# A change to a kernel

A Trainium2 kernel in raw Bass. Each change is traced through the code before it is run; then its result is given, and at the end why.

## The inputs

From the reference program:

~~~python
D_MODEL = 1024
BATCH = 1
SEQ = 256
DEPTH = 1
N_HEADS_ATTN = 8
HEAD_DIM = 64
ATTN_WIDTH = N_HEADS_ATTN * HEAD_DIM
IDX_HEADS = 8
IDX_DIM = 32
TOPK_MAX = 256
Q_BLOCK = 128
CONV_WIDTH = D_MODEL - ATTN_WIDTH
CONV_GROUPS = 8
CONV_K = 3
MIX_WIDTH = ATTN_WIDTH + CONV_WIDTH
ROPE_THETA = 500000.0
ROPE_DIM = HEAD_DIM // 4
D_FF = ((-(-8 * D_MODEL // 3)) + 255) // 256 * 256
DEEPNORM_ALPHA = (2.0 * DEPTH) ** 0.25
DEEPNORM_BETA = (8.0 * DEPTH) ** -0.25
EPS = 1e-5
NEG_INF = -1e30
IN_SPLITS = (ATTN_WIDTH, HEAD_DIM, HEAD_DIM, IDX_HEADS * IDX_DIM, IDX_DIM, IDX_HEADS,
             CONV_WIDTH, CONV_WIDTH, CONV_WIDTH)
IN_COLS = sum(IN_SPLITS)
DEPTH_2 = 2
N_MIXERS = 4
N_PER_MIXER = tuple((DEPTH_2 - m + N_MIXERS - 1) // N_MIXERS for m in range(N_MIXERS))
PLE_DIM = 256
ROPE_THETA_2 = 10000.0
EPS_2 = 1e-6
D_FF_2 = (-((-8 * D_MODEL) // 3) + 255) // 256 * 256
GLA_HEADS = 4
GLA_DK = D_MODEL // 2
GLA_DV = D_MODEL
GLA_HK = GLA_DK // GLA_HEADS
def setup_inputs(seed=0):
    out = dict(first_inputs(seed))
    for name, value in second_inputs(seed + 1).items():
        if name != "x":
            out[name + "_2"] = value
    return out
def setup_inputs(seed=0):
    import zlib
    import numpy as np
    out = dict(_drawn_inputs(seed))
    spreads = {}
    factors = {'ple_norm_2': 5.684,
     'gla_b_gate_f_2': 8.0,
     'gla_b_gate_b_2': 8.0,
     'diff_g_q_2': 3.644,
     'diff_g_k_2': 3.703,
     'diff_lam_q1_2': 2.864,
     'diff_lam_k1_2': 5.567,
     'diff_lam_k2_2': 6.176,
     'diff_g_sub_2': 2.796}
    for name, (base, spread) in spreads.items():
        noise = np.random.default_rng([zlib.crc32(name.encode()), seed]).standard_normal(out[name].shape)
        drawn = base * np.exp(spread * noise) if base else spread * noise
        out[name] = jnp.asarray(drawn.astype(out[name].dtype))
    for name, factor in factors.items():
        out[name] = (out[name] * factor).astype(out[name].dtype)
    return out
~~~

## The kernel

This version passes the check below. Parts that the changes do not touch are left out, as marked.

~~~python
from contextlib import ExitStack
import numpy as np
import concourse.bass as bass
from concourse import mybir
F32 = mybir.dt.float32
F32R = mybir.dt.float32r
ALU = mybir.AluOpType
ACT = mybir.ActivationFunctionType
AX = mybir.AxisListType.X
P = 128
T = 256
D = 1024
# ... lines 13 to 47 left out
COL_C, NC = column_of(CONSTS)
def shape_constants():
    out = np.zeros((P, NC), np.float32)
    def put(name, a):
        out[:, COL_C[name]:COL_C[name] + a.shape[1]] = a
# ... lines 53 to 56 left out
    for tag, width, half, theta in (("q", HD, 8, 500000.0), ("i", ID, 8, 500000.0), ("d", HD, 32, 10000.0)):
        rot = np.zeros((P, P))
        cos, sin = np.ones((P, T)), np.zeros((P, T))
# ... lines 60 to 81 left out
def plan():
# ... lines 83 to 103 left out
    for ph in phases:
        ph.s0, ph.j0, ph.tile0, ph.used0 = len(slabs), used["split"] // 4, tile, used[ph.by]
        if ph.slot is None:
# ... lines 107 to 123 left out
class At:
    def __init__(self, i, it=None, b=None):
        self.i, self.it, self.b = i, it, b
        self.parity = i % 2 if it is None else (1 + b) % 2
    def of(self, values):
        if self.it is None:
# ... lines 130 to 132 left out
    def lin(self, base, per):
        return base + self.i * per if self.it is None else self.it * (2 * per) + (base + (1 + self.b) * per)
# ... lines 135 to 181 left out
def build(nc, a, out):
    ctx = ExitStack()
    with ctx:
# ... lines 185 to 189 left out
        def sb(name, words, dt=F32, at=None):
            o = taken[0] if at is None else at
            if at is None:
# ... lines 193 to 199 left out
        const = sb("const", NC)
        ones = sb("ones", P)
# ... lines 202 to 215 left out
        res = sb("res", KT * T)
# ... lines 217 to 270 left out
        G = [ctx.enter_context(nc.psum_tensor(f"gemm{i}", [P, 512], F32)) for i in range(4)]
# ... lines 272 to 277 left out
        res_in, mod_set = sem("res_in"), sem("mod_set")
# ... lines 279 to 286 left out
        act_step, dve_step, pool_step = sem("act_step"), sem("dve_step"), sem("pool_step")
# ... lines 288 to 320 left out
        def C(name, n=P):
            return const[:, COL_C[name]:COL_C[name] + n]
# ... lines 323 to 330 left out
        def bc(ap, n):
            w = ap.shape[1]
# ... lines 333 to 401 left out
        def follow(ph, at):
            if at.it is not None:
# ... lines 404 to 410 left out
        def _(sp):
            sp.dma_start(rows_c[0:KT, :], a["c"][0].rearrange("(r n) -> r n", n=P)).then_inc(c_in, 16)
            sp.dma_start(ident, a["shape_constants"][:, 0:P]).then_inc(c_in, 16)
            for ph in PHASES:
# ... lines 415 to 425 left out
                def load(at, ph=ph):
                    slot = (ph.slot + at.parity) % 2
                    if ph.free[0 if at.it is not None else at.i] is not None:
                        by = {f[0] for f in (ph.free[1:] if at.it is not None else [ph.free[at.i]])}
# ... lines 430 to 440 left out
        def _(pool):
            me = Steps(pool, pool_step)
            me.did(pool.memset(ones[:, :], 1.0), set_zero)
# ... lines 444 to 456 left out
            pool.wait_ge(res_in, 4)
            pool.wait_ge(mod_set, 1)
            for t in range(KT):
                me.did(pool.tensor_scalar(tl(om, t), tl(res, t), mod[:, 8 + t:9 + t], mod[:, t:t + 1],
# ... lines 461 to 552 left out
            def late_tiles(n):
                pool.wait_ge(sd_ready, (5, 6)[n])
                for t in (4, 6):
                    me.did(pool.tensor_tensor(v3(tl(res, t, 2), 2), v3(tl(res, t, 2), 2), bc(rstd[:, 0:T], 2),
# ... lines 557 to 592 left out
        def _(act):
# ... lines 594 to 598 left out
            for rows, spec in ((rows_a, ROWS_A), (rows_b, ROWS_B)):
                n = 0
                for name, k in spec:
                    ap = a[name]
                    flat_ap = ap.rearrange(" ".join("abc"[:len(ap.shape)]) + " -> (" + " ".join("abc"[:len(ap.shape)]) + ")")
# ... lines 604 to 611 left out
            for n, bank in enumerate((X[0], X[1], X[2], G[1])):
                me.next(setup_t)
                me.did(act.activation(tl(res, n, w=512), bank[:, :], ACT.Copy), res_in)
            act.wait_ge(early_in[1], 16)
            act.dma_start(const[:, P:NC], a["shape_constants"][:, P:NC]).then_inc(const_in, 16)
# ... lines 617 to 625 left out
            def ahead(ph, at, q):
                nxt = follow(ph, at)
                if nxt is None:
# ... lines 629 to 632 left out
            def high_and_square(m, o, a0, src, hi, slots, parity):
# ... lines 634 to 636 left out
                act.activation(tl(slots, parity), tl(res, m), ACT.Square).then_inc(sq_ready, 1)
# ... lines 638 to 641 left out
            def prep(order=range(KT), free=None, squares=False, then=None, hi=ohi):
                if free:
                    wait(act, tile_done, free)
                for t in order:
# ... lines 646 to 649 left out
                    if squares:
                        me.did(act.activation(tl(sq, t), tl(res, t), ACT.Square), sq_ready)
# ... lines 652 to 675 left out
            me.again(res_in)
            for t in range(KT):
                me.did(act.activation(tl(ohi, t), tl(res, t), ACT.Identity, bias=mod[:, t:t + 1],
# ... lines 679 to 745 left out
            def layer_norm(n, squares):
                for t in range(0, KT, 2):
                    me.next(centered)
                    me.did(act.activation(tl(sq, t, 2), tl(res, t, 2), ACT.Square), sq_ready)
# ... lines 750 to 752 left out
                for t in range(KT + 1):
                    if t < KT:
                        me.did(act.activation(tl(res, t), tl(res, t), ACT.Identity, bias=b[:, t:t + 1],
                                              scale=g[:, t:t + 1]), res_ready)
                    if squares and t:
                        me.again(res_ready, less=int(t < KT))
                        me.did(act.activation(tl(sq, t - 1), tl(res, t - 1), ACT.Square), sq_ready)
# ... lines 760 to 792 left out
            for d in range(2):
# ... lines 794 to 796 left out
                me.did(act.activation(g_b[d][:, :], g_b[d][:, :], ACT.Ln, bias=ones[:, 0:1]), lg_ready)
# ... lines 798 to 897 left out
        def _(dve):
# ... lines 899 to 905 left out
            def gemm(name, one=None, after=None):
                ph = PH[name]
                def body(at):
                    for t in range(ph.tiles):
                        nxt = follow(ph, at)
                        if nxt is not None:
# ... lines 912 to 921 left out
            def prep(make, order=range(KT), free=None, hi=ohi, lo=olo):
# ... lines 923 to 928 left out
                for t in order:
                    me.did(make(t), om_ready)
                    if last is not None:
# ... lines 932 to 970 left out
            me.did(dve.tensor_scalar(res[:, :], res[:, :], ALPHA, None, ALU.mult))
# ... lines 972 to 1101 left out
            def residual(tiles, gate=None):
                def one(at, t, bank):
                    m = at.lin(t, tiles)
                    if gate is None:
                        ins = dve.tensor_tensor(tl(res, m), bank[:, 0:T], tl(res, m), ALU.add)
                    else:
                        g = mod[:, gate + m:gate + m + 1] if isinstance(m, int) else mod[:, bass.ds(m + gate, 1)]
                        ins = dve.scalar_tensor_tensor(tl(res, m), bank[:, 0:T], g, tl(res, m), ALU.mult, ALU.add)
# ... lines 1110 to 1115 left out
            def layer_norm(n):
# ... lines 1117 to 1119 left out
                for t in range(0, KT, 2):
                    me.did(dve.tensor_tensor(v3(tl(res, t, 2), 2), v3(tl(res, t, 2), 2), bc(mean[:, :], 2),
# ... lines 1122 to 1124 left out
                def scaled_tiles(t):
                    if t in (0, 2):
                        me.link(dve.tensor_tensor(v3(tl(res, t, 2), 2), v3(tl(res, t, 2), 2), bc(rstd[:, 0:T], 2),
# ... lines 1128 to 1131 left out
                def make(t):
                    scaled_tiles(t)
                    return dve.tensor_scalar(tl(om, t), tl(res, t), g[:, t:t + 1], b[:, t:t + 1], ALU.mult, ALU.add)
# ... lines 1135 to 1137 left out
            def out_gemm(name, row):
# ... lines 1139 to 1142 left out
                def after(at, t):
# ... lines 1144 to 1146 left out
                    me.did(dve.tensor_scalar(tl(om_next, m % 2), tl(res, m), B("norm_ffn_2", row + m), None, ALU.mult),
# ... lines 1148 to 1152 left out
            def ffn(k):
# ... lines 1154 to 1168 left out
                def early(at, t):
# ... lines 1170 to 1173 left out
                    dve.tensor_scalar(tl(om, m), tl(res, m), gain, None, ALU.mult).then_inc(om_ready, 1)
# ... lines 1175 to 1180 left out
            def ple(k):
# ... lines 1182 to 1186 left out
                def add(t):
                    me.next(ple_prod)
                    ins = dve.tensor_tensor(tl(res, t), tl(res, t), tl(prod, t % 2), ALU.add)
# ... lines 1190 to 1193 left out
                    me.did(dve.tensor_scalar(tl(om, t), tl(res, t), B("norm_mix_2", KT + t), None, ALU.mult), om_ready)
# ... lines 1195 to 1214 left out
            def scaled(buf, ready, k=None):
                def one(at, t, bank):
                    m = 4 * at.i + t
                    if k is None:
# ... lines 1219 to 1362 left out
        def _(pe):
            banks = Banks(pe)
            me = Steps(pe, None)
            def three(dst, st_hi, st_lo, mv_hi, mv_lo, start, stop_):
                pe.matmul(dst, st_hi, mv_hi, start=start, stop=False)
                pe.matmul(dst, st_hi, mv_lo, start=False, stop=False)
                return pe.matmul(dst, st_lo, mv_hi, start=False, stop=stop_)
            def slab_view(ph, buf, shape):
                if shape == "gate_up":
                    return buf[:, :].rearrange("p (k g n) -> p k g n", k=KT, g=2)
                k = {"down": FT, "ple": 2}.get(shape, KT)
                return buf[:, 0:ph.cols].rearrange("p (k n) -> p k n", k=k)
            def gemm(name, freed, shape="plain", olo_from=None, order=range(KT), after=None, before=None,
                     operand=(ohi, olo)):
                ph = PH[name]
                base = banks.n.get(freed.name, 0) if freed is not None else 0
                def body(at):
                    if before:
                        before(at)
                    hslot = (ph.j0 + at.parity) % 2
                    hi, lo = (slab_view(ph, b[hslot], shape) for b in (whi, wlo))
                    pe.wait_ge(lo_ready, at.lin(4 * (ph.j0 + 1), 4))
                    first = isinstance(at.i, int) and at.i == 0
                    for t in range(ph.tiles):
                        bank, n = bank_of(ph, at, t)
                        if shape == "gate_up":
                            by = gate_in if t % 2 == 0 else up_in
                            if first:
                                banks.claim(bank, by)
                            else:
                                wait(pe, by, at.lin(FT * int(name[-1]) + t // 2 - 1, 2))
                        elif shape == "down" and not first:
                            wait(pe, freed, at.lin(base - 1, 1))
                        else:
                            banks.claim(bank, freed)
                        if shape == "gate_up":
                            w = lambda v, k: v[:, k, t % 2, (t // 2) * P:(t // 2 + 1) * P]
                        elif ph.tiles == 1:
                            w = lambda v, k: v[:, k, :]
                        else:
                            w = lambda v, k: v[:, k, t * P:(t + 1) * P]
                        ks = {"down": range(FT), "ple": range(2)}.get(shape, order)
                        layer = int(name[-1]) - 1 if shape == "ple" else 0
                        for n_, k in enumerate(ks):
                            if first and t == 0 and olo_from is not None:
                                pe.wait_ge(olo_ready, olo_from + n_ + 1)
                            if first and shape == "down":
                                pe.wait_ge(actlo_ready, FT * int(name[-1]) + k + 1)
                            if shape == "token":
                                st = [tl(b, k)[:, t * P:(t + 1) * P] for b in operand]
                                ins = three(bank[:, 0:n], *st, hi[:, k, :], lo[:, k, :], n_ == 0, n_ == len(ks) - 1)
                            else:
                                src = {"down": (acthi, actlo), "ple": (p_hi, p_lo)}.get(shape, operand)
                                mv = [tl(b, k + 2 * layer) for b in src]
                                ins = three(bank[:, 0:T], w(hi, k), w(lo, k), *mv, n_ == 0, n_ == len(ks) - 1)
                        ins.then_inc(tile_done, 1)
                        if after:
                            after(at, t)
                    if first and shape == "down":
                        banks.settle(G[1])
                rounds(pe, ph, body)
                if shape == "gate_up":
                    end = FT * (int(name[-1]) + 1)
                    for t in range(4):
                        banks.skip(G[t], gate_in if t % 2 == 0 else up_in, end)
                if shape == "down":
                    banks.skip(G[0], freed, base + ph.n)
                    banks.skip(G[1], freed, base + ph.n)
            def stats(tok=False):
                banks.claim(X[0], sd_ready)
                me.next(squares_summed)
                me.seen(sq_ready, KT)
                ins = pe.matmul(X[0][:, 0:T], ones[:, :], sq_sum[:, :], start=True, stop=True)
                for tt in range(TT if tok else 0):
                    ins = pe.matmul(X[0][:, T + tt:T + tt + 1], sq_sum[:, tt * P:(tt + 1) * P], ones[:, 0:1],
                                    start=True, stop=True, skip_group_check=True)
                ins.then_inc(stat_done, 1)
            def group_stats(groups, mat, buf, ready_banks):
                for n, g in enumerate(groups):
                    bank = ready_banks[n % len(ready_banks)]
                    banks.claim(bank, sd_ready)
# ... lines 1444 to 1452 stand in the diff
                for m in range(4):
                    o = 512 * mod_half(i) + P * m
                    ins = pe.matmul(X[3][:, 4 * i + m:4 * i + m + 1], macc[:, o:o + P], ones[:, 0:1],
                                    start=True, stop=True, skip_group_check=True)
                ins.then_inc(mod_done, 1)
            pe.wait_ge(c_in, 32)
            banks.claim(X[3], c_ready)
            pe.transpose(X[3][:, 48:56], rows_c[0:KT, :], ident[0:KT, 0:KT]).then_inc(c_ready_t, 1)
            pe.wait_ge(set_zero, 3)
            banks.claim(X[3], mod_read)
            pe.wait_ge(params_in, 16 * (len(ROWS_A) + len(ROWS_B) + 4))
            banks.claim(G[0], dve_read)
            pe.transpose(G[0][:, 0:NA], rows_a[0:NA, :], ident[0:NA, 0:NA])
            pe.transpose(G[0][:, P:P + NB], rows_b[0:NB, :], ident[0:NB, 0:NB]).then_inc(setup_t, 1)
            for i in range(3):
                modulation(i)
            pe.wait_ge(x_in, 16)
            for n, bank in enumerate((X[0], X[1], X[2], G[1])):
                banks.claim(bank, res_in)
                for k in range(2):
                    for tt in range(TT):
                        ins = pe.transpose(bank[:, k * T + tt * P:k * T + (tt + 1) * P],
# ... lines 1475 to 1480 stand in the diff
            pe.wait_ge(p_in, 16)
            for layer in range(2):
                bank = X[1 + layer]
                banks.claim(bank, dve_read)
                for k in range(2):
                    for tt in range(TT):
                        o = layer * 512 + tt * 256 + k * P
                        ins = pe.transpose(bank[:, k * T + tt * P:k * T + (tt + 1) * P], pin[:, o:o + P], ident)
                ins.then_inc(setup_t, 1)
            gemm("in_idx", rope_src)
            def rotate(r):
                bank = X[(0, 1, 2, 0)[r]]
                banks.claim(bank, rot_read)
                pe.wait_ge(rope_src, (2, 4, 8, 8)[r])
                if r == 2:
                    pe.matmul(bank[:, 0:T], C("rot_q"), tl(rope_in, 4), start=True, stop=True)
                    ins = pe.matmul(bank[:, T:2 * T], C("rot_i"), tl(rope_in, 7), start=True, stop=True)
                else:
                    ins = pe.matmul(bank[:, :], C("rot_i" if r == 3 else "rot_q"), tl(rope_in, (0, 2, None, 5)[r], 2),
                                    start=True, stop=True)
                ins.then_inc(rot_done, 1)
            rotate(0)
            rotate(1)
            gemm("in_v", v_src, shape="token")
            rotate(2)
            rotate(3)
            gemm("in_gc", gc_ready)
            modulation(4)
            pe.wait_ge(roped, 4)
            for h in range(IH):
                banks.claim(G[h % 4], relu_done)
                rows = slice(ID * (h % 4), ID * (h % 4) + ID)
                q, kk = tl(rope_out, 5 + h // 4), tl(rope_out, 7)
                pe.matmul(G[h % 4][:, 0:P], q[rows, 0:P], kk[rows, 0:P], start=True, stop=True)
                pe.matmul(G[h % 4][:, P:3 * P], q[rows, P:2 * P], kk[rows, :], start=True,
                          stop=True).then_inc(idx_done, 1)
            gemm("in_hc", dve_read)
            keep_warm(X[1], 3)
            modulation(5)
            keep_warm(X[1], 4)
            gemm("in_gb", mixed_ready)
            group_stats((2, 3), C("blk"), mix_sq, X[0:2])
            def scores(i):
                banks.claim(G[i % 2], score_read)
                rows = slice(HD * (i % 2), HD * (i % 2) + HD)
                q, kk = tl(rope_out, i // 2), tl(rope_out, 4)
                pe.matmul(G[i % 2][:, 0:P], q[rows, 0:P], kk[rows, 0:P], start=True, stop=True)
                pe.matmul(G[i % 2][:, P:3 * P], q[rows, P:2 * P], kk[rows, :], start=True,
                          stop=True).then_inc(score_done, 1)
            scores(0)
            for i in range(NH + 2):
                if i + 1 < NH:
                    scores(i + 1)
                for n in MOD_TAKEN.get(i, ()):
                    modulation(n)
                if 1 <= i <= NH:
                    bank, lg = G[2 + (i - 1) % 2], tl(logit, (i - 1) % 2, w=384)
                    banks.claim(bank, pt_ready)
                    me.next(prob_ready)
                    for n in range(3):
                        ins = pe.transpose(bank[:, n * P:(n + 1) * P], lg[:, n * P:(n + 1) * P], ident)
                    ins.then_inc(trans_done, 1)
                if i >= 2:
                    h = i - 2
                    bank, pt = X[h // 2 % 2], tl(prob_t, h % 2, w=384)
                    if h % 2 == 0:
                        banks.claim(bank, mixed_ready)
                    me.next(pt_ready)
                    rows = slice(HD * (h % 2), HD * (h % 2) + HD)
                    pe.matmul(bank[rows, 0:T], vtok[:, 0:HD], pt[:, 0:T], start=True, stop=False,
                              skip_group_check=True)
                    pe.matmul(bank[rows, P:T], vtok[:, 72:72 + HD], pt[:, T:T + P], start=False, stop=True,
                              skip_group_check=True).then_inc(pv_done, 1)
            def next_operand():
                OPERANDS[0] += KT
                return OPERANDS[0]
            def mean_sums(tiles):
                for t in tiles:
                    if t == 0:
                        banks.claim(X[0], mean_ready)
                    pe.wait_ge(dve_read, STREAM[0] + t + 1)
                    ins = pe.matmul(X[0][:, 0:T], ones[:, :], tl(res, t), start=(t == 0), stop=(t == KT - 1))
                    if t == KT - 1:
                        ins.then_inc(mean_done, 1)
            def layer_norm():
                mean_sums(range(KT - 1, KT))
                banks.claim(X[1], sd_ready)
                keep_warm(X[2], 2)
                for t in range(KT):
                    if t % 2 == 0:
                        me.next(sq_ready)
                    ins = pe.matmul(X[1][:, 0:T], ones[:, :], tl(sq, t), start=(t == 0), stop=(t == KT - 1))
# ... lines 1573 to 1576 left out
            keep_warm(X[2], 3)
            gemm("out0", dve_read, olo_from=8, order=(4, 5, 6, 7, 0, 1, 2, 3),
                 after=lambda at, t: mean_sums([4 * at.i + t - 1]) if 4 * at.i + t else None)
            def ffn(k, stat):
                def after(at, t):
                    if stat and t == 0 and at.it is None and at.i == 0:
                        stats()
                gemm(f"gate_up{k}", gate_in, shape="gate_up", olo_from=next_operand(), after=after)
                STREAM[0] = banks.n[dve_read.name]
                def before(at):
                    if k == 0 and at.it is None and at.i == KT - 1:
                        mean_sums(range(KT - 2))
                gemm(f"down{k}", dve_read, shape="down", before=before,
                     after=lambda at, t: mean_sums([KT - 2]) if k == 0 and at.it is None and at.i == KT - 1 else None)
            def ple(k):
                start = next_operand()
                gemm(f"ple_proj{k}", pp_ready, shape="ple")
# ... lines 1594 to 1596 left out
            keep_warm(X[2], 4)
            ffn(0, False)
            layer_norm()
            keep_warm(X[2], 4)
# ... lines 1601 to 1610 left out
            gemm("gla_q", dve_read, after=lambda at, t: (keep_warm(X[2], 4), stats(tok=True)) if t == 0 else None)
# ... lines 1612 to 1622 left out
            gemm("gla_v", v_ready, shape="token")
            keep_warm(X[2], 5)
# ... lines 1625 to 1679 left out
            for h in range(GH):
# ... lines 1681 to 1683 left out
                for e in range(2):
                    ins = pe.matmul(G[h // 2][:, (h % 2) * T:(h % 2 + 1) * T], ones[:, :], tl(g_sq, 2 * h + e),
# ... lines 1686 to 1689 left out
            keep_warm(X[2], 2)
# ... lines 1691 to 1716 left out
            gemm("diff_v", v_ready, shape="token", operand=(dhi, xlo), after=lambda at, t: partners(6 + t) if at.i == 0 else None)
# ... lines 1718 to 1731 left out
            for i in range(NH + 2):
# ... lines 1733 to 1743 left out
                if i == NH + 1:
                    group_stats((0, 1), ones[:, :], d_nsq, G[0:2])
# ... lines 1746 to 1753 left out
            group_stats((2, 3), ones[:, :], d_nsq, G[2:4])
            start = next_operand()
            keep_warm(X[2], 4)
# ... lines 1757 to 1760 left out
            for n in range(4):
                tt, half = n // 2, n % 2
                banks.claim(G[n], out_read)
                for k in range(4):
                    ins = pe.transpose(G[n][:, k * P:(k + 1) * P], tl(res, 4 * half + k)[:, tt * P:(tt + 1) * P], ident)
# ... lines 1766 to 1771 left out
def kernel(**inputs):
# ... lines 1773 to 1777 left out
    a = {n[3:]: nc.dram_tensor(n, v.shape, F32, kind="ExternalInput").ap() for n, v in arrays.items()}
# ... lines 1779 to 1782 left out
~~~

## The check

Each version is built for the chip and then run in the instruction-level simulator with its race detector on. The run must end, and the outputs must be finite and agree with the reference within bounds. A version can fail by a data race, a semaphore race, a deadlock, NaN or inf, wrong values, a read of memory that it has not written, or a refusal by the build. The simulator fills memory that was never written with NaN and refuses most reads of bytes that still belong to an earlier tile.

## Change 1, to the kernel above

~~~diff
--- before.py
+++ after.py
@@ -1444,9 +1444,10 @@
                     me.next(sq_ready)
                     pe.matmul(bank[:, :], mat, tl(buf, 2 * g, 2), start=True, stop=True).then_inc(stat_done, 1)
             def keep_warm(bank, n, moving=None):
+                moving = const[:, 0:512] if moving is None else moving
                 banks.settle(bank)
                 for _ in range(n):
-                    pe.matmul(bank[:, :], ones[:, :], const[:, 0:512], start=True, stop=True)
+                    pe.matmul(bank[:, 0:moving.shape[1]], ones[:, :], moving, start=True, stop=True)
             def modulation(i):
                 ph = PH[f"ada{i}"]
                 pe.wait_ge(pool_summed if i in POOL_SLABS else dve_summed, ph.used0 + 1)
@@ -1475,6 +1476,7 @@
                                            tl(xin, tt, w=D)[:, (2 * n + k) * P:(2 * n + k + 1) * P], ident)
                 ins.then_inc(setup_t, 1)
             modulation(3)
+            keep_warm(G[2], 13, ones[:, :])
             banks.claim(X[3], mod_read)
             gemm("in_q", rope_src, olo_from=0)
             pe.wait_ge(const_in, 16)
~~~

### Trace

1. The diff in order.
   - `keep_warm` gains the line `moving = const[:, 0:512] if moving is None else moving`. It touches only a Python name.
   - Its matmul becomes `pe.matmul(bank[:, 0:moving.shape[1]], ones[:, :], moving, ...)`. This touches the bank's column range and the moving operand.
   - After `modulation(3)` comes `keep_warm(G[2], 13, ones[:, :])`: PSUM bank G[2], SBUF buffer `ones`, 13 matmuls. No semaphore is incremented.

2. The old calls, such as `keep_warm(X[1], 3)` and `keep_warm(X[2], 5)`, pass no `moving`. The signature already had `moving=None`, so the name becomes `const[:, 0:512]`, shape [128, 512]. The output slice is then `bank[:, 0:512]`, the whole [P, 512] bank. Stationary operand, flags and count are unchanged, so every old call emits what it did before.

3. The new call's operands. `ones = sb("ones", P)` is 128 fp32 words per partition, so `moving.shape[1]` is 128. The output is `G[2][:, 0:128]` in fp32: 512 bytes of a 2048-byte bank, one bank only. Contraction is 128 partitions on both sides and the stationary has 128 columns. Stationary and moving are the same SBUF bytes, both only read. `stats` already uses `ones` on both sides of matmuls, as stationary `ones[:, :]` and as moving `ones[:, 0:1]`, in fp32. The operand is legal by dtype and memory.

4. Is `ones` written before this read? The Pool block begins with `me.did(pool.memset(ones[:, :], 1.0), set_zero)`, the first printed Pool write. PE runs `pe.wait_ge(set_zero, 3)` before the parameter transposes, and so before `modulation(0)` and the new call. `modulation` itself reads `ones[:, 0:1]` as its moving operand after that same wait. All 128 columns come from one memset. That the count of 3 includes the memset's increment rests on Pool being the counter's source; its other increments are in left-out lines. The earlier `modulation` reads stand on the same wait.

5. Would the default operand have been unsafe here? `const[:, P:NC]` arrives with `const_in`, and `pe.wait_ge(const_in, 16)` stands after `gemm("in_q", ...)`. At the new place `const[:, 0:512]` would not yet be ordered. The call passes `ones`, so `const` is not touched.

6. Who else has G[2] at this moment? The PE lines before the call write G[0] (two parameter transposes), X[3] (the `c` transpose and modulations 0 to 3), and X[0], X[1], X[2], G[1] (the x transposes). None names G[2]. ScalarE's copies read `(X[0], X[1], X[2], G[1])`. No printed reader of G[2] exists before in_q, so a collision between PE writing and another engine reading needs an access that no printed line makes.

7. Does `banks.settle(G[2])` work on a bank never claimed? The body of `Banks` is left out. The old `keep_warm` calls all meet claimed banks; G[2] has no claim before this call. `claim` meets first-use banks throughout setup, so the class has some first-use handling; whether `settle` shares it is not shown. With no earlier reader there is nothing to wait for.

8. What follows on G[2]? `gemm("in_q", rope_src, olo_from=0)` runs its tiles with `banks.claim(bank, freed)` and a first matmul with `start=True` (`n_ == 0`) over `bank[:, 0:T]`, 256 columns. The thirteenth warm matmul left columns 0 to 127 with value 128. The Trainium skill's PSUM page says that a first matmul clears the bits of the bank over the quadrants written and overwrites, so these values are not added to. It also says matmuls complete in program order, so the write after write on PE is ordered.

9. Counters. The added matmuls have no `then_inc`, and `settle` names no semaphore of its own; the old `keep_warm` calls show that it is not a claim. Does `rope_src` accounting for in_q shift? In `claim`, the bank's pending reader is recorded at claim time, and nothing is recorded for G[2] by the new call. `setup_t`, `mod_done` and `tile_done` keep their counts. In the first trip `tile_done` still advances once per tile.

10. Neighbours: `modulation(3)` before, `banks.claim(X[3], mod_read)` after. The 13 matmuls only delay PE; other engines wait on semaphores whose order is unchanged, so no cycle is added.

11. Weighing. The riskiest new access is the PE write of G[2] before in_q, closed by the absence of any printed earlier G[2] accessor and by the `start=True` that follows. The remaining doubt is the unseen `settle` on a fresh bank. The forecast is a pass.

Verdict before the run: it passes the check (chance of passing: 91 in 100).

### Result

The version passed the check. It also gave the right result on a Trainium2 chip.

## Why change 1 passed

A near version failed with a data race:

~~~text
RaceCondition: Single-core race (core 0)
WRITE(res_72) without proper synchronization with prior op READ(res_72) which is PE instruction #38, but this WRITE is only synchronized with PE instructions through #35.
Prior Instruction I-5169 :  PE Matmult out=[dt.float32@gemm2_set:[[512, 128], [1, 512]]] in=[dt.float32@res_72_set:[[2048, 128], [1, 512]], dt.float32@ones_56_set:[[128, 128], [1, 128]]] start_tensor_calc=True stop_tensor_calc=True tile_size=(128, 128) tile_position=(0, 0) 
[cut]
~~~

From that version to this one:

~~~diff
--- before.py
+++ after.py
@@ -1445,8 +1445,8 @@
                     pe.matmul(bank[:, :], mat, tl(buf, 2 * g, 2), start=True, stop=True).then_inc(stat_done, 1)
             def keep_warm(bank, n, moving=None):
+                moving = const[:, 0:512] if moving is None else moving
                 banks.settle(bank)
                 for _ in range(n):
-                    pe.matmul(bank[:, :], ones[:, :], const[:, 0:512] if moving is None else moving,
-                              start=True, stop=True)
+                    pe.matmul(bank[:, 0:moving.shape[1]], ones[:, :], moving, start=True, stop=True)
             def modulation(i):
                 ph = PH[f"ada{i}"]
@@ -1477,6 +1477,5 @@
                 ins.then_inc(setup_t, 1)
             modulation(3)
-            pe.wait_ge(res_in, 4)
-            keep_warm(G[2], 3, res[:, 0:512])
+            keep_warm(G[2], 13, ones[:, :])
             banks.claim(X[3], mod_read)
             gemm("in_q", rope_src, olo_from=0)
~~~

The easiest place to break was the operand the new matmuls read. `keep_warm(G[2], 13, ones[:, :])` reads `ones`, whose one printed write is `pool.memset(ones[:, :], 1.0)`, and PE has already passed `pe.wait_ge(set_zero, 3)` by then. No printed line writes `ones` again, so the reads leave nothing for a later writer to wait for.

The near version read `res[:, 0:512]` instead, after `pe.wait_ge(res_in, 4)`. That wait orders the reads behind the ScalarE writes of `res`. It does nothing for the next writer. `res` is rewritten in place, for example by `dve.tensor_scalar(res[:, :], res[:, :], ALPHA, None, ALU.mult)`, and `keep_warm` attaches no `then_inc` to its matmuls. The message names PE instruction #38 reading `res_72` into `gemm2`, while the write is synchronized with PE only through #35. The cut message does not name the writing instruction; the ALPHA scaling is likely it.

The output side holds too: the new call writes `G[2][:, 0:128]`, no printed line before it touches G[2], and the later gemm starts its sums with `n_ == 0`. The deciding rule, from the message, is that a write must be ordered after earlier reads of the same bytes.

The trace in hindsight. The forecast was right. Steps 4 and 6 decided it: `ones` is written before `set_zero` reaches PE, and no printed line uses G[2] earlier. Step 4 did not say that `ones` is never rewritten in a printed line, which is the property the near version's `res` lacked.

Steps 7 and 9 rested on the left-out body of `Banks`, step 9 when it said what `claim` records; step 4 rested on left-out `set_zero` increments. The pass settles that `settle` on G[2] builds and ends there, and that `set_zero` at 3 orders the memset before the new reads under the simulator.

To carry over. When filler matmuls that signal nothing are added, check not only that their operand is already written but also whether anything later overwrites it, since only a semaphore that a later PE instruction increments can tell that writer the reads are done.
